# A change to a kernel

A Trainium2 kernel in raw Bass. Each change is traced through the code before it is run; then its result is given, and at the end why.

## The inputs

From the reference program:

~~~python
D_MODEL = 1024
BATCH = 1
SEQ = 512
DEPTH = 1
MIX_WIDTH = D_MODEL
ATTN_WIDTH = D_MODEL // 2
GDN_WIDTH = MIX_WIDTH - ATTN_WIDTH
DIFF_HEAD_DIM = 128
DIFF_QK_DIM = DIFF_HEAD_DIM // 2
DIFF_HEADS = ATTN_WIDTH // DIFF_HEAD_DIM
ATTN_BLOCK = 128
GDN_HEAD_DIM = 128
GDN_HEADS = GDN_WIDTH // GDN_HEAD_DIM
CONV_WIDTH = 4
GDN_CHUNK = 64
IN_COLS = 3 * ATTN_WIDTH + 4 * GDN_WIDTH + 2 * GDN_HEADS
N_KEYS = 128
N_EXPERTS = N_KEYS * N_KEYS
PEER_HEADS = 8
PEER_TOPK = 16
PEER_KEY_DIM = 256
PEER_HALF = PEER_KEY_DIM // 2
PEER_BLOCK = 128
MOD_CHUNKS = 6
NORM_EPS = 1e-6
NEG_INF = -1e30
kernel_name = "hymba_diffattn_gdn_peer_layer"
_drawn_inputs = setup_inputs
def setup_inputs(seed: int = 0) -> dict:
    key = jax.random.key(seed)
    ks = jax.random.split(key, 24)
    D = D_MODEL
    def nrm(k, shape, scale):
        return jax.random.normal(k, shape, jnp.float32) * scale
    dt = jnp.exp(jax.random.uniform(ks[10], (DEPTH, GDN_HEADS), jnp.float32,
                                    minval=math.log(1e-3), maxval=math.log(1e-1)))
    return {
        "x": nrm(ks[0], (BATCH, SEQ, D), 1.0),
        "c": nrm(ks[1], (BATCH, D), 1.0),
        "w_mod": nrm(ks[2], (DEPTH, D, MOD_CHUNKS * D), 0.5 * D ** -0.5),
        "b_mod": nrm(ks[3], (DEPTH, MOD_CHUNKS * D), 0.01),
        "pre_mix_gain": 1.0 + nrm(ks[4], (DEPTH, D), 0.02),
        "post_mix_gain": 1.0 + nrm(ks[5], (DEPTH, D), 0.02),
        "pre_ffn_gain": 1.0 + nrm(ks[6], (DEPTH, D), 0.02),
        "post_ffn_gain": 1.0 + nrm(ks[7], (DEPTH, D), 0.02),
        "w_in": nrm(ks[8], (DEPTH, D, IN_COLS), D ** -0.5),
        "conv_w": nrm(ks[9], (DEPTH, CONV_WIDTH, 3 * GDN_WIDTH), CONV_WIDTH ** -0.5),
        "a_log": jnp.log(jax.random.uniform(ks[11], (DEPTH, GDN_HEADS), jnp.float32,
                                             minval=1.0, maxval=16.0)),
        "dt_bias": dt + jnp.log(-jnp.expm1(-dt)),
        "lambda_q1": nrm(ks[12], (DEPTH, DIFF_QK_DIM), 0.1),
        "lambda_k1": nrm(ks[13], (DEPTH, DIFF_QK_DIM), 0.1),
        "lambda_q2": nrm(ks[14], (DEPTH, DIFF_QK_DIM), 0.1),
        "lambda_k2": nrm(ks[15], (DEPTH, DIFF_QK_DIM), 0.1),
        "attn_norm_gain": 1.0 + nrm(ks[16], (DEPTH, DIFF_HEAD_DIM), 0.02),
        "gdn_norm_gain": 1.0 + nrm(ks[17], (DEPTH, GDN_HEAD_DIM), 0.02),
        "w_out": nrm(ks[18], (DEPTH, MIX_WIDTH, D), MIX_WIDTH ** -0.5),
        "w_query": nrm(ks[19], (DEPTH, D, PEER_HEADS * PEER_KEY_DIM), D ** -0.5),
        "sub_keys": nrm(ks[20], (DEPTH, PEER_HEADS, 2, N_KEYS, PEER_HALF), PEER_HALF ** -0.5),
        "expert_down": nrm(ks[21], (DEPTH, N_EXPERTS, D), D ** -0.5),
        "expert_up": nrm(ks[22], (DEPTH, N_EXPERTS, D), D ** -0.5),
    }
def setup_inputs(seed=0):
    import zlib
    import numpy as np
    out = dict(_drawn_inputs(seed))
    spreads = {}
    factors = {'post_ffn_gain': 8.0, 'lambda_q2': 4.591, 'gdn_norm_gain': 3.018}
    for name, (base, spread) in spreads.items():
        noise = np.random.default_rng([zlib.crc32(name.encode()), seed]).standard_normal(out[name].shape)
        drawn = base * np.exp(spread * noise) if base else spread * noise
        out[name] = __import__('jax').numpy.asarray(drawn.astype(out[name].dtype))
    for name, factor in factors.items():
        out[name] = (out[name] * factor).astype(out[name].dtype)
    return out
~~~

## The kernel

This version passes the check below. Parts that the changes do not touch are left out, as marked.

~~~python
import math
from contextlib import ExitStack
import concourse.bass as bass
from concourse import mybir
F32 = mybir.dt.float32
F32R = mybir.dt.float32r
BF16 = mybir.dt.bfloat16
I32 = mybir.dt.int32
U32 = mybir.dt.uint32
ALU = mybir.AluOpType
ACT = mybir.ActivationFunctionType
AX_X = mybir.AxisListType.X
P = 128
D = 1024
SEQ = 512
KD = D // P
NB = SEQ // P
H = 4
HD = 128
QK = 64
CH = 64
NCH = SEQ // CH
EPS = 1e-6
NEG = -1e30
# ... lines 25 to 53 left out
def build(nc, x, c, mod_tiles, mod_bias_col, gain_cols, in_tiles,
# ... lines 55 to 60 left out
    with ExitStack() as ctx:
        def sem(name):
            return ctx.enter_context(nc.semaphore(name))
# ... lines 64 to 72 left out
        ident = at("ident", [P, P], F32)
# ... lines 74 to 105 left out
        qkvT = at("qkvT", [P, 12, SEQ], F32)
        u = at("u", [P, NB, 512], F32, cursor[0] - 4 * SEQ * 4)
        t_base = cursor[0]
        Tm = at("Tm", [P, NB, 512], F32)
        TT = at("TT", [P, NB, 512], F32)
# ... lines 111 to 117 left out
        wk = at("wk", [P, 4, 512], F32, t_base + 2 * 512 * 4)
        vbeta = at("vbeta", [P, NB, 512], F32, after_t)
        c_row = at("c_row", [P, D], F32, after_t + D * 4)
        masks = at("masks", [P, 10, P], F32)
# ... lines 122 to 132 left out
        xij = at("xij", [P, 2, P], I32, after_t)
        LT = at("LT", [P, NB, 512], F32, acts)
        LM = at("LM", [P, NB, 512], F32)
        QKT = at("QKT", [P, NB, 512], F32)
        wT = at("wT", [P, NB, 512], F32)
# ... lines 138 to 144 stand in the diff
            return ap.rearrange("p (h n) -> p h n", h=H)
        conv_w = mrow[:, 0:48].rearrange("p (n j) -> p n j", n=12)
        hgain = mrow[:, 48:50]
        lam_in = mrow[:, 304:560]
        lam = mrow[:, 560:564]
        eps_t = small[:, 0:1]
        ssq = small[:, 4:8]
        rstd = small[:, 8:12]
        ssq2 = small[:, 32:40]
        asm = small[:, 40:52].rearrange("p (s v) -> p s v", s=2)
        rx = small[:, 56:60]
# ... lines 156 to 161 stand in the diff
        def g16(i):
            return gsm[:, 16 * i:16 * i + 16]
        g_last = gsm[:, 144:176]
        o_ms = gsm[:, 176:208]
        def heads(g0):
# ... lines 167 to 169 left out
        bank = [ctx.enter_context(nc.psum_tensor(f"bank{i}", [P, 512], F32)) for i in range(8)]
        cursor[0] = phase
        S = at("S", [P, NB, 2 * PH, P], F32)
# ... lines 173 to 243 left out
        s_silu = sem("silu_done")
# ... lines 245 to 257 left out
        s_l2n = sem("qk_normed")
# ... lines 259 to 264 left out
        s_pt = sem("attn_transposed")
        s_ptc = sem("attn_transposed_copied")
        s_av = sem("attn_values")
        s_oa = sem("attn_out_copied")
        s_gB = sem("gdn_decay_spread")
# ... lines 270 to 276 stand in the diff
        s_tm = sem("inv_T_updated")
        s_tr = sem("inv_T_transposed")
        s_L = sem("gdn_L")
        s_LT = sem("gdn_L_transposed")
        s_LTc = sem("gdn_LT_copied")
        s_t0 = sem("inv_first_T")
        s_vt = sem("gdn_vk_transposed")
        s_vtd = sem("gdn_qk_and_vk_scaled")
        s_lm = sem("inv_masked")
        s_pp = sem("inv_P")
        s_pc = sem("inv_P_copied")
        s_tt = sem("inv_update")
# ... lines 289 to 296 stand in the diff
        s_asq = sem("attn_head_squares_then_roots")
        s_ams = sem("attn_mean_squares_then_inverse_roots")
        s_ona = sem("attn_heads_normed")
        s_wS = sem("scan_wS")
        s_vn = sem("scan_vnew")
# ... lines 302 to 454 left out
        def _(pool):
            g = nc.gpsimd
            g.memset(ident[:], 0.0)
            g.memset(ones[:], 1.0)
            g.memset(small[:, 0:1], EPS)
            g.iota(xij[:, 0, :], pattern=[[0, P]], base=0, channel_multiplier=1)
            g.iota(xij[:, 1, :], pattern=[[1, P]], base=0, channel_multiplier=0)
# ... lines 462 to 470 left out
            g.affine_select(out=ident[:], in_=ident[:], compare_op=ALU.not_equal, fill=1.0, base=0,
                            pattern=[[-1, P]], channel_multiplier=1).then_inc(s_pool, 1)
            def lo(n, j):
                pool.wait_ge(s_hi, n + 1)
                g.tensor_tensor(wlo[:, j % SPLIT, :], raw[:, j % RAW, :],
                                whi[:, j % SPLIT, :].bitcast(F32), ALU.subtract).then_inc(s_lo, 1)
            def lows(t0, t1):
                with pool.Fori(0, (t1 - t0) // RAW) as i:
                    for j in range(RAW):
                        lo(i * RAW + (t0 + j), t0 + j)
            def by_head(ap):
                return ap.rearrange("p (h n) -> p h n", h=H)
# ... lines 483 to 508 stand in the diff
                last = g.tensor_tensor(q, q, by_head(egT[:, t, :]), ALU.mult)
            last.then_inc(s_qg, 1)
            pool.wait_ge(s_uw, NB)
            for c in range(NCH - 1):
                pool.wait_ge(s_st, c + 1)
                g.tensor_tensor(by_head(carried), by_head(state[:]),
                                g_last[:, 4 * c:4 * c + 4].unsqueeze(2).to_broadcast([P, H, P]),
                                ALU.mult).then_inc(s_car, 1)
                if c >= 3:
# ... lines 518 to 520 left out
                    o = by_head(onat[:, b, 0:512])
                    g.tensor_tensor(o, o, o_ms[:, 8 * b:8 * b + 4].unsqueeze(2).to_broadcast([P, H, P]),
# ... lines 523 to 525 left out
            for b in (0, 2):
                pool.wait_ge(s_yg, b // 2 + 1)
                g.tensor_tensor(xn[:, b, :], xn[:, b, :], xs2[:, b, :], ALU.add).then_inc(s_x1[b], 1)
            lows(T_QUERY, T_DOWN)
            for n in range(T_DOWN, T_DOWN + 2):
                pool.wait_ge(s_hi, n + 1)
                g.tensor_tensor(wlo4[:, n % WSLOT, :], raw[:, n % RAW, :],
                                whi4[:, n % WSLOT, :].bitcast(F32), ALU.subtract).then_inc(s_lo, 1)
            act_cells = act_dram.rearrange("n p s -> (n p s)").unsqueeze(1)
            expert_rows = expert_tiles.rearrange("n p d -> (n p) d")
            gate_cells = gate_flat.unsqueeze(1)
# ... lines 537 to 573 left out
            for b in (0, 2):
                pool.wait_ge(s_ygf, b // 2 + 1)
                g.tensor_tensor(yo[:, b, :], yo[:, b, :], x1[:, b, :], ALU.add).then_inc(s_yo[b], 1)
        @block.scalar
        def _(act):
            sc = nc.scalar
            def hi(n):
                raw_wait(act, n)
                if n >= T_DOWN:
                    sc.copy(whi4[:, n % WSLOT, :], raw[:, n % RAW, :]).then_inc(s_hi, 1)
# ... lines 584 to 586 left out
                sc.copy(whi[:, n % SPLIT, :], raw[:, n % RAW, :]).then_inc(s_hi, 1)
            act.wait_ge(s_crow, 16)
            sc.activation(c_row[:], c_row[:], ACT.Silu).then_inc(s_cc, 1)
            act.wait_ge(s_x, 16 * NB)
            for b in range(NB):
                sc.activation(qkvT[:, 0:2, :], xn[:, b, :].rearrange("p (a n) -> p a n", a=2),
# ... lines 593 to 601 left out
            sc.copy(baw_hi[:], baw[:]).then_inc(s_bas, 1)
            act.wait_ge(s_xij, 1)
            def shifted(half, buf):
                for k in range(KD + 1):
# ... lines 606 to 613 left out
                    if k >= 1:
# ... lines 615 to 620 left out
                        sc.copy(act_hi[:, k - 1, :], buf[:, (k - 1) % 4, :]).then_inc(s_hhi, 1)
                    if half == 0 and k in (1, 3, 5, 7):
                        hi((k - 1) // 2)
            shifted(0, wk)
# ... lines 625 to 627 left out
            for b in range(NB):
                sc.copy(va[:, b, :], bank[b][:]).then_inc(s_nat, 1)
# ... lines 630 to 632 left out
            for b in range(NB):
                sc.activation(zs[:, b, :], bank[4 + b][:], ACT.Silu).then_inc(s_nat, 1)
# ... lines 635 to 644 left out
            sc.activation(lam[:, 0:2], lam[:, 0:2], ACT.Exp).then_inc(s_lame, 1)
            act.wait_ge(s_lam, 2)
            sc.activation(g16(G_BETA), g16(G_BETA), ACT.Exp, scale=-1.0)
            sc.activation(g16(G_SP), g16(G_AY), ACT.Exp, scale=-1.0)
            sc.activation(alog4, alog4, ACT.Exp)
            sc.drain()
            sc.activation(g16(G_SP), g16(G_SP), ACT.Ln, bias=1.0).then_inc(s_lame, 1)
            def exps(i):
                act.wait_ge(s_mx, i + 1)
                n = (i % NB + 1) * P
                for m in range(2):
                    last = sc.activation(pr[:, i % 2, m, 0:n], pr[:, i % 2, m, 0:n], ACT.Exp,
# ... lines 657 to 659 left out
            def copy_t(i):
# ... lines 661 to 664 left out
                sc.copy(pT[:, i % 2, 0:n], bank[6][:, 0:n]).then_inc(s_ptc, 1)
            for s in range(T_OUT - SLOT0):
# ... lines 667 to 673 left out
                if s in (10, 14):
                    g = (s - 10) // 4
                    act.wait_ge(s_conv, 4 * g + 4)
                    sc.activation(qkvT[:, 4 * g:4 * g + 4, :], qkvT[:, 4 * g:4 * g + 4, :],
                                  ACT.Silu).then_inc(s_silu, 1)
                    if g == 0:
                        act.wait_ge(s_modu, N_MOD)
                    act.wait_ge(s_silu, g + 1)
                    for n in range(4 * g, 4 * g + 4):
                        sc.activation(l2r[:, n, :], qkvT[:, n, :], ACT.Square).then_inc(s_sq, 1)
            for n in range(8):
# ... lines 685 to 700 stand in the diff
            sc.activation(g16(G_DEC), g16(G_DEC), ACT.Exp)
            sc.activation(g_last, g_last, ACT.Exp).then_inc(s_de, 1)
# ... lines 703 to 710 stand in the diff
                    act.wait_ge(s_pp, n + 1)
# ... lines 712 to 717 stand in the diff
                        sc.copy(TT[:, m % NB, :], bank[4 + m % 2][:]).then_inc(s_tc, 1)
            for t in range(NB):
                act.wait_ge(s_uw, t + 1)
                if t == 0:
                    act.wait_ge(s_qg, 1)
                sc.copy(u[:, t, :], bank[2 * (t % 2)][:])
                sc.copy(wT[:, t, :], bank[2 * (t % 2) + 1][:]).then_inc(s_uwc, 1)
            def gate_copy(g):
                act.wait_ge(s_gsp, g + 1)
                for half in range(2):
                    last = sc.copy((gate_m, gate_f)[g][:, half * 512:(half + 1) * 512], bank[6 + half][:])
                last.then_inc(s_gate, 1)
            def head_squares(b, g0):
                for g in range(g0, g0 + H):
                    last = sc.activation(TT[:, b, (g % H) * HD:(g % H + 1) * HD],
                                         onat[:, b, g * HD:(g + 1) * HD], ACT.Square,
# ... lines 734 to 740 left out
            for c in range(NCH):
                t = c // 2
                r = slice(CH * (c % 2), CH * (c % 2) + CH)
                act.wait_ge(s_qkv, c + 1)
                sc.copy(onat[r, t, 512:1024], bank[2 + c % 2][r, :]).then_inc(s_oc, 1)
# ... lines 746 to 805 left out
            for n in range(16):
# ... lines 807 to 809 left out
                sc.copy(qTs[:, n % 2, :], bank[n % 4][:]).then_inc(s_qT, 1)
                hi(T_QUERY + n + 2)
            def hi_of_down(i, j, t0):
                n = T_DOWN + 3 + t0 + j
                act.wait_ge(s_raw[n % RAW], i * 16 + 16 * (n // RAW + 1))
                sc.copy(whi4[:, n % WSLOT, :], raw[:, n % RAW, :]).then_inc(s_hi, 1)
# ... lines 816 to 825 left out
            def picked_exp(b):
                act.wait_ge(s_best, b + 1)
                sc.activation(pick[:, 2, :], best[:].rearrange("p h k -> p (h k)"),
                              ACT.Exp).then_inc(s_gexp, 1)
# ... lines 830 to 839 left out
            def round_coef(t, j):
                act.wait_ge(s_cf, t + 1)
                sc.copy(chi[:, j % WSLOT, :], coef[:, j % WSLOT, :]).then_inc(s_chi, 1)
# ... lines 843 to 847 left out
            def up_ahead(t, i, j, more):
                if more:
# ... lines 850 to 853 left out
                    sc.copy(whi4[:, n % WSLOT, :], raw[:, n % RAW, :]).then_inc(s_hi, 1)
# ... lines 855 to 879 left out
        def _(pe):
# ... lines 881 to 937 left out
            for b in range(NB):
                last = nc.tensor.transpose(bank[3][:, b * 8:b * 8 + 8], baT[:, b * P:(b + 1) * P],
                                           ident[0:8, 0:8])
            last.then_inc(s_ba, 1)
            def scores(i):
# ... lines 943 to 951 left out
                for m in range(2):
                    r = slice(m * QK, (m + 1) * QK)
# ... lines 954 to 956 left out
            def transposes(i):
# ... lines 958 to 960 left out
                for j in range(i % NB + 1):
                    last = nc.tensor.transpose(bank[6][:, j * P:(j + 1) * P],
                                               pr[:, i % 2, 0, j * P:(j + 1) * P], ident[:])
                last.then_inc(s_pt, 1)
            def values(i):
# ... lines 966 to 969 left out
                for j in range(b + 1):
                    last = mm(bank[7][:, 0:HD], pT[:, i % 2, j * P:(j + 1) * P],
                              va[:, j, h * HD:(h + 1) * HD], start=(j == 0), stop=(j == b))
# ... lines 973 to 1001 left out
            def blk(t):
                return slice(t * P, (t + 1) * P)
            def hs(h):
                return slice(h * HD, (h + 1) * HD)
# ... lines 1006 to 1008 left out
            mm(bank[7][:, 0:16], masks[:, M_U, :], g16(G_LOG), start=True, stop=True).then_inc(s_gc, 1)
            for t in range(NB):
# ... lines 1011 to 1016 left out
                for h in range(H):
                    last = mm(bank[ROW_BANK[t]][:, hs(h)], gB[:, 4 * t + h, :], masks[:, M_U, :],
                              start=True, stop=True)
                last.then_inc(s_row, 1)
# ... lines 1021 to 1024 left out
            for t in range(NB):
                for h in range(H):
                    last = mm(bank[4 + t][:, hs(h)], qkvT[:, 4 + h, blk(t)], qkvT[:, 4 + h, blk(t)],
                              start=True, stop=True)
                last.then_inc(s_kg, 1)
            pe.wait_ge(s_de, NB + 1)
            for t in range(NB):
                pe.wait_ge(s_L, t + 1)
# ... lines 1033 to 1038 stand in the diff
                if t >= 2:
                    pe.wait_ge(s_vtd, t - 1)
                for h in range(H):
                    last = mm(bank[6 + t % 2][:, hs(h)], qkvT[:, 4 + h, blk(t)], qkvT[:, h, blk(t)],
                              start=True, stop=True)
                last.then_inc(s_kg, 1)
            def vk_transposes(t):
                if t == 0:
                    pe.wait_ge(s_silu, 3)
                pe.wait_ge(s_vtd, NB + t)
                for h in range(H):
                    nc.tensor.transpose(bank[6][:, hs(h)], qkvT[:, 8 + h, blk(t)], ident[:])
                for h in range(H):
                    last = nc.tensor.transpose(bank[7][:, hs(h)], qkvT[:, 4 + h, blk(t)], ident[:])
                last.then_inc(s_vt, 1)
            def level_p(n):
                t = n % NB
                pe.wait_ge(s_lm, n + 1)
                if n < NB:
                    pe.wait_ge(s_td, n + 1)
# ... lines 1059 to 1062 left out
                for h in range(H):
                    last = mm(bank[t % 2][:, hs(h)], LM[:, t, hs(h)], Tm[:, t, hs(h)], start=True, stop=True)
                last.then_inc(s_pp, 1)
            def level_t(n):
                k, t = divmod(n, NB)
                pe.wait_ge(s_pc, n + 1)
                if n < NB:
                    pe.wait_ge(s_td, n + 1)
                else:
                    pe.wait_ge(s_tc, n - NB + 1)
                if n == 0:
                    pe.wait_ge(s_LTc, NB)
# ... lines 1075 to 1079 left out
                else:
                    pe.wait_ge(s_td, NB + t - 1)
                for h in range(H):
                    if k < 4:
                        last = mm(bank[2 + t % 2][:, hs(h)], TT[:, t, hs(h)], PM[:, t, hs(h)],
                                  start=True, stop=True)
                    else:
                        last = mm(bank[4 + t % 2][:, hs(h)], PM[:, t, hs(h)], TT[:, t, hs(h)],
                                  start=True, stop=True)
                last.then_inc(s_tt, 1)
            def t_transposes(n):
# ... lines 1091 to 1094 left out
                for h in range(H):
                    last = nc.tensor.transpose(bank[4 + t % 2][:, hs(h)], Tm[:, t, hs(h)], ident[:])
                last.then_inc(s_tr, 1)
            for n in range(5 * NB + 1):
# ... lines 1099 to 1104 left out
                if n in QK_STEPS:
                    qk_products(QK_STEPS.index(n))
                if n in VK_STEPS:
                    vk_transposes(VK_STEPS.index(n))
            for t in range(NB):
                pe.wait_ge(s_td, NB + t + 1)
                if t == 0:
                    pe.wait_ge(s_td, 2 * NB)
# ... lines 1113 to 1115 left out
                for h in range(H):
                    mm(bank[2 * (t % 2)][:, hs(h)], TT[:, t, hs(h)], vbeta[:, t, hs(h)], start=True, stop=True)
                for h in range(H):
                    last = mm(bank[2 * (t % 2) + 1][:, hs(h)], kbeg[:, t, hs(h)], TT[:, t, hs(h)],
                              start=True, stop=True)
                last.then_inc(s_uw, 1)
            def gate_row(g):
                for k in range(KD):
                    last = mm(bank[6 + k // 4][:, blk(k % 4)],
                              gcol[:, g, k:k + 1].to_broadcast([P, P]), ident[:], start=True, stop=True)
# ... lines 1126 to 1129 left out
            for c in range(NCH):
                t = c // 2
                r = slice(CH * (c % 2), CH * (c % 2) + CH)
# ... lines 1133 to 1159 left out
            def head_transposes(k):
# ... lines 1161 to 1166 left out
                for b in range(NB):
                    last = nc.tensor.transpose(bank[6 + k % 2][:, blk(b)], onat[:, b, blk(k)], ident[:])
# ... lines 1169 to 1184 left out
            for k in range(KD):
# ... lines 1186 to 1190 left out
                for b in range(NB):
                    last = nc.tensor.transpose(bank[4 + k % 4][:, blk(b)], xs2[:, b, blk(k)], ident[:])
# ... lines 1193 to 1224 left out
            def up_tile(t, j, start, stop):
                pe.wait_ge(s_lo, t + (T_UP + 1))
                pe.wait_ge(s_clo, t + 1)
                for b in range(NG):
# ... lines 1229 to 1231 left out
                    for half in range(2):
                        w = slice(half * 512, (half + 1) * 512)
# ... lines 1234 to 1249 left out
                up_tile(t, t % 4, False, t == N_TILES - 1)
        @block.vector
        def _(dve):
            v = nc.vector
            tt, ts, stt = v.tensor_tensor, v.tensor_scalar, v.scalar_tensor_tensor
# ... lines 1255 to 1273 stand in the diff
            tt(masks[:, M_U, :], masks[:, M_U, :], ident[:], ALU.add)
            for k in range(6):
                ts(xk[:, k * P:(k + 1) * P], xo, k, None, ALU.logical_shift_right)
            v.drain()
            ts(masks[:, M_FIRST, :], xk[:, 0:P], 1, None, ALU.is_equal)
            ts(masks[:, MT:MT + 6, :], xk[:, 0:6 * P].rearrange("p (k n) -> p k n", k=6), 1, None,
               ALU.is_equal)
            v.drain()
# ... lines 1282 to 1288 stand in the diff
                    dve.wait_ge(s_cc, 1)
                part, k = mod_order(m)
                if m < 16:
                    t = modr[:, m % 8, :]
                    dve.wait_ge(s_modl[m % 8], 16 * (m // 8 + 1))
# ... lines 1294 to 1296 left out
                v.tensor_tensor_reduce(out=t, in0=t, in1=c_row[:], scale=1.0, scalar=0.0, op0=ALU.mult,
                                       op1=ALU.add, accum_out=modcol[:, part, k:k + 1]).then_inc(s_modu, 1)
            def mod_columns(half, k0, k1):
                v.drain()
                w = slice(k0, k1)
                tt(bcol[:, half, w], modcol[:, 3 * half, w], modbcol[:, 3 * half, w], ALU.add)
                tt(acol[:, half, w], modcol[:, 3 * half + 1, w], modbcol[:, 3 * half + 1, w], ALU.add)
                v.drain()
                stt(out=acol[:, half, w], in0=acol[:, half, w], scalar=1.0, in1=gaincol[:, half, w],
                    op0=ALU.add, op1=ALU.mult).then_inc(s_cols, 1)
            def gate_columns():
# ... lines 1308 to 1310 left out
                tt(gcol[:], gates, biases, ALU.add)
                v.drain()
                tt(gcol[:], gcol[:], gaincol[:, 2:4, :], ALU.mult).then_inc(s_gcol, 1)
            def low(half, k, buf):
                dve.wait_ge(s_hhi, KD * half + k + 1)
                tt(act_lo[:, k, :], buf[:, k % 4, :], act_hi[:, k, :].bitcast(F32),
                   ALU.subtract).then_inc(s_hlo, 1)
            dve.wait_ge(s_c, 16 * 3)
            for r in range(4):
                for m in range(4 * r, 4 * r + 4):
                    mod_tile(m)
                    if m == 1:
                        dve.wait_ge(s_ssq, NB)
                        ts(rstd, ssq, 1.0 / D, EPS, ALU.mult, ALU.add).then_inc(s_msq, 1)
# ... lines 1325 to 1328 left out
                if r >= 1:
                    low(0, 2 * r - 2, wk)
                    low(0, 2 * r - 1, wk)
            low(0, KD - 2, wk)
            low(0, KD - 1, wk)
            dve.wait_ge(s_bas, 1)
            tt(baw_lo[:], baw[:], baw_hi[:].bitcast(F32), ALU.subtract).then_inc(s_bas, 1)
            for m in range(16, 28):
                mod_tile(m)
            def conv(n):
                dve.wait_ge(s_used, T_GDN + n + 1)
                o = qkvT[:, n, :]
                ps = bank[n % 2]
                ts(o, ps[:], conv_w[:, n, 3:4], None, ALU.mult)
                for j in (2, 1, 0):
                    s = 3 - j
                    v.drain()
                    last = stt(out=o[:, s:], in0=ps[:, 0:SEQ - s], scalar=conv_w[:, n, j:j + 1],
                               in1=o[:, s:], op0=ALU.mult, op1=ALU.add)
# ... lines 1348 to 1353 left out
            v.tensor_reduce(lam[:, 0:2], l64[:, 0:2, :], AX_X, ALU.add).then_inc(s_lam, 1)
            ts(hgain[:, 0:1], hgain[:, 0:1], 1.0 - LAMBDA_INIT, None, ALU.mult)
# ... lines 1356 to 1360 left out
            tt(lam[:, 2:3], lam[:, 0:1], lam[:, 1:2], ALU.subtract)
            v.drain()
            ts(lam[:, 2:3], lam[:, 2:3], LAMBDA_INIT, -1.0, ALU.add, ALU.mult)
# ... lines 1364 to 1367 left out
            v.tensor_copy(th(g16(G_BETA)), ba[:, :, 0:4])
            tt(th(g16(G_Y)), ba[:, :, 4:8], dt4.unsqueeze(1).to_broadcast([P, NB, H]), ALU.add)
            v.drain()
            stt(out=g16(G_AY), in0=g16(G_Y), scalar=-1.0, in1=g16(G_Y), op0=ALU.mult,
                op1=ALU.max).then_inc(s_lam, 1)
            dve.wait_ge(s_lame, 2)
            ts(g16(G_BETA), g16(G_BETA), 1.0, None, ALU.add)
            stt(out=g16(G_SP), in0=g16(G_Y), scalar=0.0, in1=g16(G_SP), op0=ALU.max, op1=ALU.add)
            v.drain()
            v.reciprocal(g16(G_BETA), g16(G_BETA))
            stt(out=th(g16(G_LOG)), in0=th(g16(G_SP)), scalar=-1.0,
                in1=alog4.unsqueeze(1).to_broadcast([P, NB, H]), op0=ALU.mult, op1=ALU.mult)
            def biased(i):
                h, b = divmod(i, NB)
                n = (b + 1) * P
                if b == 0:
                    stt(out=bias[:, h % 2, :], in0=rel[:], scalar=-(2.0 ** (-8.0 * (h + 1) / H)),
                        in1=negm[:], op0=ALU.mult, op1=ALU.add)
# ... lines 1386 to 1389 left out
                for m in range(2):
                    v.tensor_tensor_reduce(out=pr[:, i % 2, m, 0:n], in0=bank[2 + 2 * (i % 2) + m][:, 0:n],
                                           in1=bias[:, h % 2, 512 - n:512], scale=1.0, scalar=-3e38,
                                           op0=ALU.add, op1=ALU.max, accum_out=asm[:, i % 2, m:m + 1])
                v.drain()
                ts(asm[:, i % 2, 2:4], asm[:, i % 2, 0:2], -1.0, None, ALU.mult).then_inc(s_mx, 1)
            def difference(i):
# ... lines 1397 to 1402 left out
                ts(pr[:, i % 2, 0, 0:n], pr[:, i % 2, 0, 0:n], a[:, 0:1], None, ALU.mult)
                v.drain()
                stt(out=pr[:, i % 2, 0, 0:n], in0=pr[:, i % 2, 1, 0:n], scalar=a[:, 1:2],
                    in1=pr[:, i % 2, 0, 0:n], op0=ALU.mult, op1=ALU.add).then_inc(s_pd, 1)
            def attn_out(i):
                h, b = divmod(i, NB)
                dve.wait_ge(s_av, i + 1)
                v.tensor_copy(onat[:, b, h * HD:(h + 1) * HD],
                              bank[7][:, 0:HD]).then_inc(s_oa, 1)
            v.drain()
            def decay_spread():
                v.tensor_copy(gB[:], g16(G_LOG).unsqueeze(2).to_broadcast([P, 16, P])).then_inc(s_gB, 1)
# ... lines 1415 to 1428 left out
                    mod_tile(m)
                if s == 6:
                    mod_columns(1, 0, KD)
                    gate_columns()
            dve.wait_ge(s_gc, 1)
# ... lines 1434 to 1490 stand in the diff
                tt(by_head(kbeg[:, t, :]), by_head(bank[7][:]), bc(g16(G_BEXP), t), ALU.mult)
                tt(by_head(kdec[:, t, :]), by_head(bank[7][:]), bc(g16(G_DEC), t),
                   ALU.mult).then_inc(s_vtd, 1)
            def updated(n):
                k, t = divmod(n, NB)
                dve.wait_ge(s_tt, n + 1)
                if k < 4:
                    tt(Tm[:, t, :], Tm[:, t, :], bank[2 + t % 2][:], ALU.subtract).then_inc(s_tm, 1)
                else:
                    tt(TT[:, t, :], TT[:, t, :], bank[4 + t % 2][:], ALU.subtract).then_inc(s_td, 1)
            for n in range(5 * NB):
                updated(n)
                if n in QK_STEPS:
                    decayed_qk(QK_STEPS.index(n))
                if n in VK_STEPS:
                    scaled_vk(VK_STEPS.index(n))
                if n + NB < 5 * NB:
                    v.drain()
                    masked(n + NB)
            def mean_squares(t):
                dve.wait_ge(s_osq, t + 1)
                rows = o_ms[:, 8 * t + 4:8 * t + 8]
                ts(rows, rows, 1.0 / HD, EPS, ALU.mult, ALU.add).then_inc(s_oms, 1)
# ... lines 1514 to 1517 left out
            def normed_heads(t):
# ... lines 1519 to 1523 left out
                tt(by_head(o), by_head(o), rows.unsqueeze(2).to_broadcast([P, H, P]),
                   ALU.mult).then_inc(s_on, 1)
            dve.wait_ge(s_uwc, NB)
            for c in range(NCH):
                t = c // 2
                r = slice(CH * (c % 2), CH * (c % 2) + CH)
                dve.wait_ge(s_wS, c + 1)
                tt(vnew[r, :], u[r, t, :], bank[0][r, :], ALU.subtract).then_inc(s_vn, 1)
                if c == 1:
                    dve.wait_ge(s_asq, 1)
                    ts(heads(0), heads(0), 1.0 / HD, EPS, ALU.mult, ALU.add).then_inc(s_ams, 1)
# ... lines 1535 to 1539 left out
                if c < NCH - 1:
                    dve.wait_ge(s_car, c + 1)
                    dve.wait_ge(s_kv, c + 1)
                    tt(state[:], carried, bank[1][:], ALU.add).then_inc(s_st, 1)
# ... lines 1544 to 1550 left out
            for k in range(KD):
                dve.wait_ge(s_ohi, k + 1)
                stt(out=act_lo[:, k, :], in0=bank[6 + k % 2][:], scalar=hgain[:, k // 4:k // 4 + 1],
                    in1=act_hi[:, k, :].bitcast(F32), op0=ALU.mult, op1=ALU.subtract).then_inc(s_olo, 1)
            def block_mean(b):
                dve.wait_ge(s_yq, b + 1)
                tt(rstd[:, b:b + 1], ssq2[:, 2 * b:2 * b + 1], ssq2[:, 2 * b + 1:2 * b + 2], ALU.add)
                v.drain()
                ts(rstd[:, b:b + 1], rstd[:, b:b + 1], 1.0 / D, EPS, ALU.mult, ALU.add).then_inc(s_ym, 1)
# ... lines 1560 to 1563 left out
            def y_gated(b):
                for half in range(2):
                    w = slice(half * 512, (half + 1) * 512)
                    last = stt(out=xs2[:, b, w], in0=bank[4 * half + b][:], scalar=rstd[:, b:b + 1],
# ... lines 1568 to 1570 left out
            def x1_added(b):
                v.drain()
                tt(xn[:, b, :], xn[:, b, :], xs2[:, b, :], ALU.add).then_inc(s_x1[b], 1)
            def x1_mean(pair):
                dve.wait_ge(s_ssq, NB + 2 + 2 * pair)
                w = slice(2 * pair, 2 * pair + 2)
                ts(rx[:, w], ssq[:, w], 1.0 / D, EPS, ALU.mult, ALU.add).then_inc(s_msq, 1)
            def x1_root(pair):
                dve.wait_ge(s_rt, 2 + pair)
                w = slice(2 * pair, 2 * pair + 2)
                v.reciprocal(rx[:, w], rx[:, w]).then_inc(s_rx, 1)
            def x1_scaled(b):
                ts(xs2[:, b, :], xn[:, b, :], rx[:, b:b + 1], None, ALU.mult).then_inc(s_xs1, 1)
# ... lines 1584 to 1610 left out
            for k in range(0, KD, 2):
# ... lines 1612 to 1614 left out
                ts(hfl2[:, (k + 1) % 4, :], bank[4 + (k + 1) % 4][:], acol[:, 1, k + 1:k + 2], bcol[:, 1, k + 1:k + 2],
                   ALU.mult, ALU.add).then_inc(s_hfo, 1)
# ... lines 1617 to 1624 left out
            def splits(count):
                for _ in range(count):
                    n = split[0]
                    dve.wait_ge(s_hi, n + 1)
                    tt(wlo4[:, n % WSLOT, :], raw[:, n % RAW, :], whi4[:, n % WSLOT, :].bitcast(F32),
                       ALU.subtract).then_inc(s_lo, 1)
# ... lines 1631 to 1693 left out
            def retrieve(b):
# ... lines 1695 to 1710 left out
                tt(best[:], best[:], gsum[:, 0:PH].unsqueeze(2).to_broadcast([P, PH, TOPK]),
                   ALU.subtract).then_inc(s_best, 1)
# ... lines 1713 to 1754 left out
            def clo_of(t):
                dve.wait_ge(s_chi, t + 1)
                tt(clo[:, t % WSLOT, :], coef[:, t % WSLOT, :], chi[:, t % WSLOT, :].bitcast(F32),
                   ALU.subtract).then_inc(s_clo, 1)
            def add_row(k):
# ... lines 1760 to 1767 left out
                if k == 0:
                    ts(ysp[:], rows[:, 0, :], c, None, ALU.mult).then_inc(s_axpy, 1)
                else:
                    stt(out=ysp[:], in0=rows[:, k % ROWS, :], scalar=c, in1=ysp[:], op0=ALU.mult,
                        op1=ALU.add).then_inc(s_axpy, 1)
# ... lines 1773 to 1791 left out
            def out_mean(n):
# ... lines 1793 to 1796 left out
                ts(rstd[:, b:b + 1], rstd[:, b:b + 1], 1.0 / D, EPS, ALU.mult, ALU.add).then_inc(s_ym, 1)
# ... lines 1798 to 1808 left out
            def out_added(n):
                b = FINISH[n]
                v.drain()
                tt(yo[:, b, :], yo[:, b, :], x1[:, b, :], ALU.add).then_inc(s_yo[b], 1)
# ... lines 1813 to 1875 left out
~~~

## The check

Each version is built for the chip and then run in the instruction-level simulator with its race detector on. The run must end, and the outputs must be finite and agree with the reference within bounds. A version can fail by a data race, a semaphore race, a deadlock, NaN or inf, wrong values, a read of memory that it has not written, or a refusal by the build. The simulator fills memory that was never written with NaN and refuses most reads of bytes that still belong to an earlier tile. The race detector takes semaphore waits and drains, with what follows from them, as order. Queue order serves between TensorE's matmuls and transposes, except in the row-tile case below; on another engine it does not order a compute instruction's write after an earlier compute instruction's read, whatever the distance. It also counts as data races, when nothing orders them, two engines on one PSUM bank and 32-partition quadrant, reads included; two matmuls from different row tiles of one tiling mode into one bank and quadrant; and two Pool instructions in which different Q7 cores both read or both write the same 16 partitions, the cores being counted from each operand's start partition. A wait on an engine's compute instruction covers its earlier compute instructions. Most reads of SBUF or PSUM bytes last written under another tensor's name are refused, padding included.

## Change 1, to the kernel above

~~~diff
--- before.py
+++ after.py
@@ -138,7 +138,8 @@
         egT = at("egT", [P, NB, 512], F32, cursor[0] - NB * 512 * 4)
         gB = at("gB", [P, 16, P], F32, cursor[0] - NB * 512 * 4)
         carried = vbeta[:, 0, :]
-        M_INCL, M_STRICT, M_U, M_FIRST, MT = 0, 1, 2, 3, 4
+        M_NOT_STRICT, M_NOT_U, M_U, M_FIRST, MT = 0, 1, 2, 3, 4
+        M_STRICT = M_NOT_U
         def mask4(m):
             return masks[:, m, :].unsqueeze(1).to_broadcast([P, H, P])
         def by_head(ap):
@@ -156,6 +157,7 @@
         G_BETA, G_Y, G_AY, G_SP, G_CUM, G_EXP, G_DEC, G_BEXP, G_LOG = range(9)
         QK_STEPS = (4, 5, 6, 7)
         VK_STEPS = (9, 11, 13, 15)
+        V_STEPS = (1, 2, 4, 6)
         L2_ORDER = (4, 5, 6, 7, 0, 1, 2, 3)
         ROW_BANK = [0, 2, 3, 1]
         SUM_BANK = [2, 3, 4, 5, 6, 4, 5, 6]
@@ -270,7 +272,7 @@
         s_gc = sem("gdn_cumsum")
         s_gcc = sem("gdn_cumsum_copied")
         s_row = sem("gdn_decay_rows")
-        s_du = [sem("gdn_decay_args_even"), sem("gdn_decay_args_odd")]
+        s_du = [sem("gdn_decay_args"), sem("gdn_decay_args_transposed")]
         s_de = sem("gdn_decay_exp")
         s_kg = sem("gdn_grams")
         s_tc = sem("inv_T_transpose_copied")
@@ -289,8 +291,7 @@
         s_td = sem("inv_T_ready")
         s_uw = sem("gdn_uw")
         s_uwc = sem("gdn_uw_copied")
-        s_arg = sem("gdn_decay_differences")
-        s_mk = sem("gdn_decays_masked")
+        s_t1 = sem("inv_first_T_transposed")
         s_qg = sem("q_decayed")
         s_car = sem("scan_state_decayed")
         s_osq = sem("gdn_head_squares")
@@ -483,26 +484,6 @@
             lows(0, T_OUT)
             pool.wait_ge(s_sc, H * NB)
             g.memset(zeros[:], 0.0).then_inc(s_zm, 1)
-            for t in range(0, NB, 2):
-                pool.wait_ge(s_arg, t + 1)
-                g.tensor_tensor(by_head(LM[:, t, :]), by_head(QKT[:, t, :]), mask4(M_INCL), ALU.mult)
-                g.drain()
-                g.tensor_tensor(by_head(QKT[:, t, :]), by_head(QKT[:, t, :]), mask4(M_U),
-                                ALU.mult).then_inc(s_du[0], 1)
-            for t in range(NB):
-                pool.wait_ge(s_de, t + 1)
-                g.tensor_tensor(by_head(LM[:, t, :]), by_head(LM[:, t, :]), mask4(M_STRICT),
-                                ALU.mult).then_inc(s_mk, 1)
-            for t in range(NB):
-                pool.wait_ge(s_L, t + 1)
-                g.tensor_tensor(by_head(Tm[:, t, :]), by_head(LM[:, t, :]), mask4(M_FIRST), ALU.mult)
-                g.drain()
-                g.tensor_tensor(by_head(Tm[:, t, :]), ident[:].unsqueeze(1).to_broadcast([P, H, P]),
-                                by_head(Tm[:, t, :]), ALU.subtract).then_inc(s_t0, 1)
-            pool.wait_ge(s_de, NB + 1)
-            for t in range(NB):
-                g.tensor_tensor(by_head(QKT[:, t, :]), by_head(QKT[:, t, :]), mask4(M_U),
-                                ALU.mult).then_inc(s_mk, 1)
             pool.wait_ge(s_kg, 2 * NB)
             for t in range(NB):
                 q = qkvT[:, 0:H, t * P:(t + 1) * P]
@@ -685,16 +666,22 @@
                 act.wait_ge(s_l2, n + 1)
                 sc.activation(l2r[:, L2_ORDER[n], :], bank[SUM_BANK[n]][:], ACT.Ln,
                               bias=eps_t).then_inc(s_l2r, 1)
-            for n in range(8):
+            def inverse_norm(n):
                 act.wait_ge(s_l2r, n + 1)
                 r = l2r[:, L2_ORDER[n], :]
                 sc.activation(r, r, ACT.Exp, scale=-0.5).then_inc(s_l2e, 1)
+            for n in range(4):
+                inverse_norm(n)
             for t in range(NB):
-                act.wait_ge(s_du[t % 2], t // 2 + 1)
+                act.wait_ge(s_du[0], t + 1)
                 sc.activation(LM[:, t, :], LM[:, t, :], ACT.Exp, scale=-1.0).then_inc(s_de, 1)
+            for n in range(4, 8):
+                inverse_norm(n)
             act.wait_ge(s_row, NB)
             for t in range(NB):
-                sc.activation(egT[:, t, :], bank[ROW_BANK[t]][:], ACT.Exp)
+                last = sc.activation(egT[:, t, :], bank[ROW_BANK[t]][:], ACT.Exp)
+            last.then_inc(s_de, 1)
+            act.wait_ge(s_du[1], NB + 1)
             for t in range(NB):
                 sc.activation(QKT[:, t, :], QKT[:, t, :], ACT.Exp)
             sc.activation(g16(G_EXP), g16(G_CUM), ACT.Exp)
@@ -703,8 +690,13 @@
             for t in range(NB):
                 act.wait_ge(s_LT, t + 1)
                 sc.copy(LT[:, t, :], bank[t][:]).then_inc(s_LTc, 1)
+                act.wait_ge(s_t1, t + 1)
+                sc.copy(TT[:, t, :], bank[4 + t][:]).then_inc(s_td, 1)
             act.wait_ge(s_conv, 12)
-            sc.activation(qkvT[:, 8:12, :], qkvT[:, 8:12, :], ACT.Silu).then_inc(s_silu, 1)
+            def silu_v(h):
+                last = sc.activation(qkvT[:, 8 + h, :], qkvT[:, 8 + h, :], ACT.Silu)
+                if h == H - 1:
+                    last.then_inc(s_silu, 1)
             for k in range(1, 6):
                 for t in range(NB):
                     n = (k - 1) * NB + t
@@ -712,6 +704,8 @@
                     if k > 1:
                         act.wait_ge(s_tt, n - NB + 1)
                     sc.copy(PM[:, t, :], bank[t % 2][:]).then_inc(s_pc, 1)
+                    if n in V_STEPS:
+                        silu_v(V_STEPS.index(n))
                     if 2 <= n < 4 * NB + 2:
                         m = n - 2
                         act.wait_ge(s_tr, m + 1)
@@ -1033,6 +1027,10 @@
                 for h in range(H):
                     last = nc.tensor.transpose(bank[t][:, hs(h)], LM[:, t, hs(h)], ident[:])
                 last.then_inc(s_LT, 1)
+                pe.wait_ge(s_t0, t + 1)
+                for h in range(H):
+                    last = nc.tensor.transpose(bank[4 + t][:, hs(h)], Tm[:, t, hs(h)], ident[:])
+                last.then_inc(s_t1, 1)
             def qk_products(t):
                 if t == 0:
                     pe.wait_ge(s_l2n, 8)
@@ -1255,19 +1253,16 @@
             def bc(ap16, t):
                 return ap16[:, 4 * t:4 * t + 4].unsqueeze(2).to_broadcast([P, H, P])
             dve.wait_ge(s_pool, 1)
-            ge = wk[:, 0, 0:P]
             lt = wk[:, 0, P:2 * P]
             same = wk[:, 0, 2 * P:3 * P]
             xo = wk[:, 1, 0:P].bitcast(I32)
             xk = wk[:, 2:4, :].rearrange("p a n -> p (a n)").bitcast(I32)
-            tt(ge, xij[:, 0, :], xij[:, 1, :], ALU.is_ge)
             tt(lt, xij[:, 0, :], xij[:, 1, :], ALU.is_lt)
             tt(masks[:, M_STRICT, :], xij[:, 0, :], xij[:, 1, :], ALU.is_gt)
             tt(xo, xij[:, 0, :], xij[:, 1, :], ALU.bitwise_xor)
             v.drain()
             ts(same, xo, CH, None, ALU.is_lt)
             v.drain()
-            tt(masks[:, M_INCL, :], ge, same, ALU.mult)
             tt(masks[:, M_U, :], lt, same, ALU.mult)
             tt(masks[:, M_STRICT, :], masks[:, M_STRICT, :], same, ALU.mult)
             v.drain()
@@ -1282,7 +1277,9 @@
             tt(masks[:, MT:MT + 6, :], masks[:, MT:MT + 6, :],
                lt.unsqueeze(1).to_broadcast([P, 6, P]), ALU.mult)
             tt(masks[:, M_FIRST, :], masks[:, M_FIRST, :], masks[:, M_STRICT, :], ALU.mult)
+            ts(masks[:, M_NOT_STRICT, :], masks[:, M_STRICT, :], -1.0, NEG, ALU.add, ALU.mult)
             v.drain()
+            ts(masks[:, M_NOT_U, :], masks[:, M_U, :], -1.0, -NEG, ALU.add, ALU.mult)
             ts(negm[:], rel[:], 0.0, NEG, ALU.is_lt, ALU.mult).then_inc(s_xij, 1)
             def mod_tile(m):
                 if m == 0:
@@ -1434,57 +1431,64 @@
             v.tensor_copy(g16(G_CUM), bank[7][:, 0:16]).then_inc(s_gcc, 1)
             v.memset(state[:], 0.0).then_inc(s_st, 1)
             v.drain()
-            def masked_args(t):
-                v.drain()
-                tt(by_head(LM[:, t, :]), by_head(QKT[:, t, :]), mask4(M_INCL), ALU.mult)
-                v.drain()
-                tt(by_head(QKT[:, t, :]), by_head(QKT[:, t, :]), mask4(M_U), ALU.mult).then_inc(s_du[1], 1)
             for t in range(NB):
                 dve.wait_ge(s_row, t + 1)
                 row = by_head(bank[ROW_BANK[t]][:])
+                for out, m, ready in ((LM, M_NOT_STRICT, s_du[0]), (QKT, M_NOT_U, s_du[1])):
+                    for h in range(H):
+                        last = stt(out=out[:, t, h * HD:(h + 1) * HD], in0=row[:, h, :],
+                                   scalar=g16(G_CUM)[:, 4 * t + h:4 * t + h + 1], in1=masks[:, m, :],
+                                   op0=ALU.subtract, op1=ALU.add)
+                    last.then_inc(ready, 1)
                 for s in range(2):
                     r = slice(CH * s, CH * (s + 1))
                     tt(g16(G_DEC)[r, 4 * t:4 * t + 4], row[r, :, CH * s + CH - 1],
                        g16(G_CUM)[r, 4 * t:4 * t + 4], ALU.subtract)
                     c = 2 * t + s
-                    v.tensor_copy(g_last[:, 4 * c:4 * c + 4], row[:, :, CH * s + CH - 1])
-                tt(by_head(QKT[:, t, :]), row, bc(g16(G_CUM), t), ALU.subtract).then_inc(s_arg, 1)
-                if t == 1:
-                    masked_args(1)
-            for n in range(8):
+                    last = v.tensor_copy(g_last[:, 4 * c:4 * c + 4], row[:, :, CH * s + CH - 1])
+            last.then_inc(s_du[1], 1)
+            def qk_normed(n):
                 dve.wait_ge(s_l2e, n + 1)
                 c = L2_ORDER[n]
                 stt(out=qkvT[:, c, :], in0=qkvT[:, c, :], scalar=HD ** -0.5 if c < 4 else 1.0,
                     in1=l2r[:, c, :], op0=ALU.mult, op1=ALU.mult).then_inc(s_l2n, 1)
-                if n == 3:
-                    masked_args(3)
-            for t in range(NB):
+            def first_level(t):
                 dve.wait_ge(s_kg, t + 1)
-                dve.wait_ge(s_mk, t + 1)
-                tt(LM[:, t, :], LM[:, t, :], bank[4 + t][:], ALU.mult)
-                v.drain()
-                tt(by_head(LM[:, t, :]), by_head(LM[:, t, :]), bc(g16(G_BETA), t),
-                   ALU.mult).then_inc(s_L, 1)
+                dve.wait_ge(s_de, t + 1)
+                for h in range(H):
+                    w = slice(h * HD, (h + 1) * HD)
+                    last = stt(out=LM[:, t, w], in0=LM[:, t, w],
+                               scalar=g16(G_BETA)[:, 4 * t + h:4 * t + h + 1], in1=bank[4 + t][:, w],
+                               op0=ALU.mult, op1=ALU.mult)
+                last.then_inc(s_L, 1)
+                v.drain()
+                tt(by_head(Tm[:, t, :]), by_head(LM[:, t, :]), mask4(M_FIRST), ALU.mult)
+                v.drain()
+                tt(by_head(Tm[:, t, :]), ident[:].unsqueeze(1).to_broadcast([P, H, P]),
+                   by_head(Tm[:, t, :]), ALU.subtract).then_inc(s_t0, 1)
             def decayed_qk(t):
                 if t == 0:
-                    dve.wait_ge(s_de, NB + 1)
+                    dve.wait_ge(s_de, NB + 2)
                     tt(g16(G_BEXP), g16(G_BETA), g16(G_EXP), ALU.mult)
                 dve.wait_ge(s_kg, NB + t + 1)
-                dve.wait_ge(s_mk, NB + t + 1)
                 tt(QKT[:, t, :], QKT[:, t, :], bank[6 + t % 2][:], ALU.mult).then_inc(s_vtd, 1)
             def masked(n):
                 k, t = divmod(n, NB)
                 if k >= 1:
                     dve.wait_ge(s_pp, n - NB + 1)
                 tt(by_head(LM[:, t, :]), by_head(LT[:, t, :]), mask4(MT + 1 + k), ALU.mult).then_inc(s_lm, 1)
+            def first_masked(t):
+                dve.wait_ge(s_LTc, t + 1)
+                masked(t)
+            for n in range(6):
+                qk_normed(n)
             for t in range(NB):
-                dve.wait_ge(s_LTc, t + 1)
-                tt(by_head(TT[:, t, :]), by_head(LT[:, t, :]), mask4(MT), ALU.mult)
-                v.drain()
-                tt(by_head(TT[:, t, :]), ident[:].unsqueeze(1).to_broadcast([P, H, P]),
-                   by_head(TT[:, t, :]), ALU.subtract).then_inc(s_td, 1)
-                dve.wait_ge(s_t0, t + 1)
-                masked(t)
+                first_level(t)
+                if t >= 1:
+                    first_masked(t - 1)
+                if t >= 2:
+                    qk_normed(t + 4)
+            first_masked(NB - 1)
             def scaled_vk(t):
                 dve.wait_ge(s_vt, t + 1)
                 tt(by_head(vbeta[:, t, :]), by_head(bank[6][:]), bc(g16(G_BETA), t), ALU.mult)
~~~

### Trace

1. The hunks in order.
   - Names: `M_INCL` becomes `M_NOT_STRICT` (0); `M_NOT_U` (1) shares its index with `M_STRICT`.
   - `V_STEPS` is added.
   - Semaphores: `s_du` is renamed, `s_arg` and `s_mk` go, `s_t1` comes.
   - Pool: the masking of `LM`, `QKT` and `Tm` is removed.
   - ACT: the inverse norms split 4 + 4; `LM` exps wait on `s_du[0]`; `egT` exps gain an `s_de` increment; `s_du[1]` is waited before the `QKT` exps.
   - ACT: copies `bank[4 + t]` to `TT` with `s_td`; the V silu is split by head.
   - PE: transposes `Tm` into `bank[4 + t]`, with `s_t1`.
   - DVE: additive masks; fused `stt` for `LM` and `QKT`; `first_level` and `first_masked`; changed order of `qk_normed`.

2. Mask values. `(strict - 1) * NEG` is 0 where strict is 1 and +1e30 elsewhere. The `LM` argument becomes row - cum + 1e30, and `scale=-1.0` gives exp(-1e30) = 0. `(U - 1) * (-NEG)` is 0 or -1e30, and the `QKT` exp gives 0 there. The numbers equal the old masked products.
   Does writing `M_NOT_U` over index 1 destroy a mask that is still needed? Its readers, the `M_FIRST` product and the `M_NOT_STRICT` line, stand before `v.drain()`; the overwrite stands after it. `M_U` already had the identity added. The MT indices reach 4 + 1 + 4 = 9 of 10. Closed by that drain.

3. Operands of the new `stt`: in0 is one PSUM row slice [128,128], the scalar is an SBUF [P,1] fp32, and in1 is an SBUF mask. The Trainium skill allows one PSUM tensor input for VectorE, and this has one. `first_level` has `LM` in SBUF and `bank[4 + t]` in PSUM, which is also one. Legal.

4. Counts. `s_du[0]` gets 4. `s_du[1]` gets 4 from `QKT` and 1 after the loop, so 5 = `NB + 1`, as ACT waits. `s_de`: four `LM` exps make 4, the last `egT` makes 5, `g_last` makes 6. `decayed_qk` waits 6; PE waits 5 before its transposes. `first_level(t)` waits t + 1, up to 4. `s_silu` ends at 3, since only h = 3 increments it. `s_td` gets 4 from ACT and then DVE's from k = 4. DVE's `updated(16)` waits `s_tt` 17, which PE reaches after its `s_td` 4 wait, so the two sources are ordered.

5. PSUM row banks. `ROW_BANK = [0, 2, 3, 1]`. DVE trip t reads bank `ROW_BANK[t]` in this order: four `LM` stts, increment `s_du[0]`, four `QKT` stts, increment `s_du[1]`, two rounds of `G_DEC` and `g_last`. ACT reads the same banks in `sc.activation(egT[:, t, :], bank[ROW_BANK[t]][:], ACT.Exp)`.
   Which waits stand before those ACT reads? `s_du[0]` up to 4, the `s_l2r` waits of `inverse_norm(4..7)` (ACT's own increments), and `act.wait_ge(s_row, NB)`, which is PE's.
   - t = 0, bank 0: `s_du[0]` >= 4 is DVE's last `LM` stt of trip 3. It covers everything earlier, all of trip 0 included. Ordered.
   - t = 1 and 2, banks 2 and 3: the same.
   - t = 3, bank 1: `s_du[0]` = 4 comes from the fourth `LM` stt of trip 3. After it DVE still reads bank 1 in `out=QKT[:, 3, ...]` (four times), in `tt(g16(G_DEC)[r, 12:16], row[...], ...)` and in `v.tensor_copy(g_last[...], row[...])`. None of them is earlier than the increment ACT has seen.

6. Could another edge order DVE's late bank 1 reads before ACT's `egT` for t = 3? The covering wait is `act.wait_ge(s_du[1], NB + 1)`, and it is printed after the `egT` loop, ahead of the `QKT` exps. PE's `s_row` increment for t = 3 precedes DVE's trip 3 altogether. The reverse direction has none either: DVE waits on nothing of ACT's between `s_row` 4 and the end of its trip. The hunk prints ACT's whole stretch from `inverse_norm` to the `egT` loop, so no wait is hidden.
   The old code waited `s_du[1]` >= 2, which `masked_args(3)` gave after every row read; that edge went with the removed block. The Trainium skill (PSUM) says ScalarE and VectorE reading one bank and quadrant at once collide, reads against reads included, and the check counts it. In time ACT has about one `LM` exp, four norm exps and three `egT` exps between, so an overlap is unlikely in fact; but no semaphore states the order. This is a finding.

7. The other new bank uses. PE's `Tm` transposes into `bank[4 + t]` follow `s_t0` t + 1, which comes after DVE read that bank in `first_level(t)`. ACT reads it after `s_t1`. PE reuses banks 4 to 7 later: `level_p(n)` for n < 4 waits `s_td` n + 1, so by n = 3 all four copies are done, before `qk_products(0)` at n = 4. Bank 4's `t_transposes(0)` follows `level_t(0)`, which waits `s_td` 1. LT transposes into banks 0 to 3 follow `s_L` t + 1 and `s_de` 5, so both DVE's and ACT's row reads are over. Closed.

8. `LM` hazards. `first_masked(t)` rewrites `LM[:, t]` after `s_LTc` t + 1, hence after PE's transpose read it; DVE's own `M_FIRST` read is followed by a drain. `Tm` gets its drain between the product and the subtraction. Pool's read of `egT` is covered through `s_kg` 8, which PE gives after its `s_de` 5 wait. Closed.

9. Deadlock. DVE's `first_masked(t - 1)` waits ACT's `s_LTc` t, which needs PE's `s_LT` t and `s_t1` t - 1, both fed by earlier `first_level` trips. `qk_normed(7)` comes at t = 3, before anything that waits `s_l2n` 8. The V silus finish at n = 6 on ACT; `vk_transposes(0)` is at n = 9. No cycle.

10. Space sharing. `Tm` blocks 2 and 3 are now written before `qk_normed(6)` and `(7)` read `l2r[2]` and `l2r[3]`. Where `l2r` lies stands in left-out lines, so nothing is concluded.

11. Weighing. Masks, counts, banks 4 to 7 and the queue cycles hold. The fault that the printed lines establish is on bank 1: ACT's `egT[:, 3, :]` read against DVE's `QKT`, `G_DEC` and `g_last` reads of trip 3, unordered because the `s_du[1]` wait comes one loop too late. It depends on the detector judging by order and not by time, which is how the check describes it. Forecast: a data race, as a PSUM bank conflict.

Verdict before the run: it fails with a data race (chance of passing: 15 in 100).

### Result

The version failed with a data race.

~~~text
PsumBankConflict: PSUM bank conflict (core 0): Activation READ(bank1) and the earlier DVE READ(bank1) both use PSUM bank 1, partitions 0-31, and nothing orders them: the earlier instruction is DVE instruction #421 and engine Activation is only synchronized with DVE instructions through #413.
Prior Instruction I-7614 : DVE TensorCopy out=[dt.float32@gsm_95_set+172:[[288, 128], [1, 4]]] in=[dt.float32@bank1_set+127:[[512, 128], [128, 4]]]  update:S[gdn_decay_args_transposed]++1
[cut]
~~~

## Trying a fix

Steps 5 and 6 of the trace found it. DVE #421 copies from `bank1_set+127` into `gsm_95_set+172`: `g_last` with c = 7, trip 3's last row read. By count #413 is that trip's fourth `LM` `stt`, so `s_du[1]` at 5 must stand before ACT's `egT` reads.

~~~diff
--- before.py
+++ after.py
@@ -679,8 +679,8 @@
                 inverse_norm(n)
             act.wait_ge(s_row, NB)
+            act.wait_ge(s_du[1], NB + 1)
             for t in range(NB):
                 last = sc.activation(egT[:, t, :], bank[ROW_BANK[t]][:], ACT.Exp)
             last.then_inc(s_de, 1)
-            act.wait_ge(s_du[1], NB + 1)
             for t in range(NB):
                 sc.activation(QKT[:, t, :], QKT[:, t, :], ACT.Exp)
~~~

The fifth `s_du[1]` increment is on DVE instruction #421, so the moved wait covers every row read before ACT touches the banks. DVE's printed row loop waits on nothing of ACT's, so no cycle arises, and no count changes. The remaining risk is the place of `l2r`: the `s_modu` wait before its squares makes an overlay on `c_row` likely rather than one on `Tm`. A fault hidden by the first remains possible but unlikely. Chance of passing: 86 in 100.

The patched version passed the check.

The run confirms that the moved wait orders the bank 1 reads and that no second fault shows in the check; the patched version was not run on a chip. The patch cures the fault. It gives up a possible overlap of the first three `egT` exps with the rest of trip 3; a wait inside the loop for t = 3 would also do. The forecast's overlay of `l2r` on `c_row` is a guess at left-out lines, and the pass does not show where it lies.

## Why change 1 failed

The deciding rule, two engines on one bank and quadrant with reads included, is in the check and the Trainium skill's PSUM page. In the starting kernel ACT waited for `s_du[1]` to reach 2 before the `egT` loop, and `masked_args(3)` gave that count after all the row reads.

On a chip an overlap raises an error and corrupts reads; nothing prevents one, though whether it occurs was not run.

The trace in hindsight. The forecast was right, by the real cause. Steps 5 and 6 decided it, and they hold. The result confirms that no other edge ordered the pair. Step 6's "an overlap is unlikely in fact" is an estimate that no run shows. Step 7's order for `t_transposes` leans on left-out lines, and step 10 left the place of `l2r` open. The patched version keeps those lines and passes, so neither is a fault in the check.

To carry over. When one engine's several accesses to a PSUM bank and quadrant come before another engine's, check that the other engine's first access there is ordered, directly or through other waits, after the last of them, small column copies included. An increment that stands between them covers only the earlier ones.
